# Row pitch and start offsets of the matmul moving operands in SBUF: wider rows for the normalised activations and FFN hidden tiles, spacer tiles, and a packed layout for the last FFN's input

A Trainium2 kernel in Tile, reviewed for correctness before it was run.

## The reference

~~~python
import math
import jax, jax.numpy as jnp
from jax import lax
import numpy as np
D_MODEL = 1024
BATCH = 1
SEQ = 256
DEPTH = 2
CHUNK = 64
N_META = 16
Q_BLOCK = 128
N_MIXERS = 3
NEG_INF = -1e30
REL_BUCKETS = 32
REL_MAX_DIST = 128
REL_HEADS = 16
D_FF = 2816
A_HEADS = 8
A_HD = 64
A_VD = 2 * A_HD
B_HEADS = 16
B_Q_RANK = 256
B_KV_RANK = 256
B_VD = 64
IDX_HEADS = 8
IDX_DIM = 64
TOPK_MAX = 256
C_Q_HEADS = 16
C_KV_HEADS = 2
C_GROUP = C_Q_HEADS // C_KV_HEADS
C_HD = 64
WINDOW = 128
WINDOW_CHUNKS = -(-WINDOW // CHUNK)
C_BEHIND = WINDOW_CHUNKS * CHUNK
kernel_name = "chunked_hybrid_diff_dsa_swa_macaron"
def _rms_norm(x, g=None, eps=1e-6):
    xf = x.astype(jnp.float32)
    y = xf * lax.rsqrt(jnp.mean(xf * xf, axis=-1, keepdims=True) + eps)
    if g is not None:
        y = y * g.astype(jnp.float32)
    return y.astype(x.dtype)
def _swiglu(x, wi, wo):
    a, b = jnp.split(x @ wi, 2, axis=-1)
    return (jax.nn.silu(a) * b) @ wo
def _chunk_id(p):
    return jnp.where(p < N_META, 0, 1 + (p - N_META) // CHUNK)
def _rel_bucket(rel):
    half = REL_BUCKETS // 2
    max_exact = half // 2
    n = jnp.abs(rel)
    large = max_exact + (jnp.log(jnp.maximum(n, 1).astype(jnp.float32) / max_exact)
                         / math.log(REL_MAX_DIST / max_exact) * (half - max_exact)).astype(jnp.int32)
    large = jnp.minimum(large, half - 1)
    return jnp.where(rel > 0, half, 0) + jnp.where(n < max_exact, n, large)
def _rel_bias(rel_bias, rel):
    return rel_bias[_rel_bucket(rel)]
def _to_blocks(a):
    b, s = a.shape[:2]
    return jnp.moveaxis(a.reshape(b, s // Q_BLOCK, Q_BLOCK, *a.shape[2:]), 1, 0)
def _from_blocks(a):
    nb, b = a.shape[:2]
    return jnp.moveaxis(a, 0, 1).reshape(b, nb * Q_BLOCK, *a.shape[3:])
def _diff_attention(h, pos, cid, w_in, qk_norm, lam, subln, lambda_init, rel_bias):
    bsz, t, _ = h.shape
    q, k, v = jnp.split(h @ w_in, [2 * A_HEADS * A_HD, 4 * A_HEADS * A_HD], axis=-1)
    q = _rms_norm(q.reshape(bsz, t, A_HEADS, 2, A_HD), qk_norm[0])
    k = _rms_norm(k.reshape(bsz, t, A_HEADS, 2, A_HD), qk_norm[1])
    v = v.reshape(bsz, t, A_HEADS, A_VD)
    lf = lam.astype(jnp.float32)
    lam_full = jnp.exp(jnp.dot(lf[0], lf[1])) - jnp.exp(jnp.dot(lf[2], lf[3])) + lambda_init
    scale = A_HD ** -0.5
    def block(qb, qpos):
        nq = qpos.shape[0]
        bias = _rel_bias(rel_bias, pos[None, :] - qpos[:, None])
        bias = bias.reshape(nq, t, 2, A_HEADS).transpose(2, 3, 0, 1)
        logits = jnp.einsum("bqhmd,bkhmd->bmhqk", qb, k).astype(jnp.float32) * scale + bias
        visible = cid[None, :] <= _chunk_id(qpos)[:, None]
        p = jax.nn.softmax(jnp.where(visible, logits, NEG_INF), axis=-1)
        pd = p[:, 0] - lam_full * p[:, 1]
        return jnp.einsum("bhqk,bkhe->bqhe", pd.astype(v.dtype), v)
    o_meta = block(q[:, :N_META], pos[:N_META])
    o_real = _from_blocks(lax.map(lambda a: block(*a),
                                  (_to_blocks(q[:, N_META:]), pos[N_META:].reshape(-1, Q_BLOCK))))
    o = jnp.concatenate([o_meta, o_real], axis=1)
    o = _rms_norm(o, subln) * (1.0 - lambda_init)
    return o.reshape(bsz, t, A_HEADS * A_VD)
def _dsa_attention(h, pos, cid, w_in, latent_norm, w_uq, q_norm, w_uv, rel_bias, k_sel):
    bsz, t, _ = h.shape
    c_q, c_kv, k_idx, w_idx = jnp.split(
        h @ w_in, [B_Q_RANK, B_Q_RANK + B_KV_RANK, B_Q_RANK + B_KV_RANK + IDX_DIM], axis=-1)
    c_q = _rms_norm(c_q, latent_norm[0])
    c_kv = _rms_norm(c_kv, latent_norm[1])
    q_abs, q_idx = jnp.split(c_q @ w_uq, [B_HEADS * B_KV_RANK], axis=-1)
    q_abs = _rms_norm(q_abs.reshape(bsz, t, B_HEADS, B_KV_RANK), q_norm)
    q_idx = q_idx.reshape(bsz, t, IDX_HEADS, IDX_DIM)
    k_idx = _rms_norm(k_idx)
    w_idx = w_idx * IDX_HEADS ** -0.5
    gather = jax.vmap(lambda src, idx: src[idx])
    def block(qa, qi, wi, qpos):
        cid_q = _chunk_id(qpos)
        act = jax.nn.relu(jnp.einsum("bqhd,bsd->bqhs", qi, k_idx) * IDX_DIM ** -0.5)
        score = jnp.einsum("bqh,bqhs->bqs", wi, act).astype(jnp.float32)
        score = jnp.where(cid[None, :] <= cid_q[:, None], score, NEG_INF)
        _, sel = lax.top_k(score, k_sel)
        kv = gather(c_kv, sel)
        valid = cid[sel] <= cid_q[None, :, None]
        bias = _rel_bias(rel_bias, pos[sel] - qpos[None, :, None])
        logits = (jnp.einsum("bqhr,bqkr->bqhk", qa, kv).astype(jnp.float32) * B_KV_RANK ** -0.5
                  + jnp.swapaxes(bias, -1, -2))
        p = jax.nn.softmax(jnp.where(valid[:, :, None, :], logits, NEG_INF), axis=-1)
        o_lat = jnp.einsum("bqhk,bqkr->bqhr", p.astype(kv.dtype), kv)
        o = jnp.einsum("bqhr,hrd->bqhd", o_lat, w_uv)
        return o.reshape(o.shape[0], o.shape[1], B_HEADS * B_VD)
    o_meta = block(q_abs[:, :N_META], q_idx[:, :N_META], w_idx[:, :N_META], pos[:N_META])
    o_real = _from_blocks(lax.map(lambda a: block(*a),
                                  (_to_blocks(q_abs[:, N_META:]), _to_blocks(q_idx[:, N_META:]),
                                   _to_blocks(w_idx[:, N_META:]), pos[N_META:].reshape(-1, Q_BLOCK))))
    return jnp.concatenate([o_meta, o_real], axis=1)
def _swa_attention(h, w_in, qk_norm, sinks, rel_bias):
    bsz, t, _ = h.shape
    q, k, v = jnp.split(h @ w_in, [C_Q_HEADS * C_HD, (C_Q_HEADS + C_KV_HEADS) * C_HD], axis=-1)
    q = _rms_norm(q.reshape(bsz, t, C_Q_HEADS, C_HD), qk_norm[0])
    k = _rms_norm(k.reshape(bsz, t, C_KV_HEADS, C_HD), qk_norm[1])
    v = v.reshape(bsz, t, C_KV_HEADS, C_HD)
    sink = sinks.astype(jnp.float32).reshape(C_KV_HEADS, C_GROUP, 1, 1)
    def attend(qb, kb, vb, qpos, kpos, visible):
        nq, nk = qb.shape[1], kb.shape[1]
        bias = _rel_bias(rel_bias, kpos[None, :] - qpos[:, None])
        bias = bias.transpose(2, 0, 1).reshape(C_KV_HEADS, C_GROUP, nq, nk)
        qg = qb.reshape(bsz, nq, C_KV_HEADS, C_GROUP, C_HD)
        logits = jnp.einsum("bqgjd,bkgd->bgjqk", qg, kb).astype(jnp.float32) * C_HD ** -0.5 + bias
        logits = jnp.where(visible, logits, NEG_INF)
        logits = jnp.concatenate([logits, jnp.broadcast_to(sink, logits.shape[:-1] + (1,))], axis=-1)
        p = jax.nn.softmax(logits, axis=-1)[..., :-1]
        o = jnp.einsum("bgjqk,bkgd->bqgjd", p.astype(vb.dtype), vb)
        return o.reshape(bsz, nq, C_Q_HEADS * C_HD)
    meta_pos = jnp.arange(N_META)
    o_meta = attend(q[:, :N_META], k[:, :N_META], v[:, :N_META], meta_pos, meta_pos,
                    jnp.ones((N_META, N_META), dtype=bool))
    pad = ((0, 0), (C_BEHIND, 0), (0, 0), (0, 0))
    k_pad = jnp.pad(k[:, N_META:], pad)
    v_pad = jnp.pad(v[:, N_META:], pad)
    band = Q_BLOCK + C_BEHIND
    def real_block(qb, blk):
        start = blk * Q_BLOCK
        fq = start + jnp.arange(Q_BLOCK)
        fk = start - C_BEHIND + jnp.arange(band)
        kb = jnp.concatenate([k[:, :N_META], lax.dynamic_slice_in_dim(k_pad, start, band, axis=1)], axis=1)
        vb = jnp.concatenate([v[:, :N_META], lax.dynamic_slice_in_dim(v_pad, start, band, axis=1)], axis=1)
        cq, ck = fq // CHUNK, fk // CHUNK
        in_window = ((fk[None, :] >= 0) & (ck[None, :] <= cq[:, None])
                     & (ck[None, :] >= cq[:, None] - WINDOW_CHUNKS))
        visible = jnp.concatenate([jnp.ones((Q_BLOCK, N_META), dtype=bool), in_window], axis=1)
        kpos = jnp.concatenate([meta_pos, N_META + fk])
        return attend(qb, kb, vb, N_META + fq, kpos, visible)
    nblk = (t - N_META) // Q_BLOCK
    o_real = _from_blocks(lax.map(lambda a: real_block(*a), (_to_blocks(q[:, N_META:]), jnp.arange(nblk))))
    return jnp.concatenate([o_meta, o_real], axis=1)
def setup_inputs(seed: int = 0) -> dict:
    key = jax.random.key(seed)
    ks = iter(jax.random.split(key, 32))
    f32 = jnp.float32
    n_a = len(range(0, DEPTH, N_MIXERS))
    n_b = len(range(1, DEPTH, N_MIXERS))
    n_c = len(range(2, DEPTH, N_MIXERS))
    def w(shape, fan_in):
        return jax.random.normal(next(ks), shape, f32) * fan_in ** -0.5
    def gain(shape):
        return 1.0 + 0.05 * jax.random.normal(next(ks), shape, f32)
    def rnd(shape, s):
        return s * jax.random.normal(next(ks), shape, f32)
    return {
        "x": jax.random.normal(next(ks), (BATCH, SEQ, D_MODEL), f32),
        "meta_tokens": rnd((N_META, D_MODEL), 1.0),
        "rel_bias": rnd((REL_BUCKETS, REL_HEADS), 0.5),
        "ln_ffn1": gain((DEPTH, D_MODEL)),
        "ffn1_wi": w((DEPTH, D_MODEL, 2 * D_FF), D_MODEL),
        "ffn1_wo": w((DEPTH, D_FF, D_MODEL), D_FF),
        "ln_mix": gain((DEPTH, D_MODEL)),
        "w_out": w((DEPTH, D_MODEL, D_MODEL), D_MODEL),
        "ln_ffn2": gain((DEPTH, D_MODEL)),
        "ffn2_wi": w((DEPTH, D_MODEL, 2 * D_FF), D_MODEL),
        "ffn2_wo": w((DEPTH, D_FF, D_MODEL), D_FF),
        "a_w_in": w((n_a, D_MODEL, 4 * A_HEADS * A_HD + A_HEADS * A_VD), D_MODEL),
        "a_qk_norm": gain((n_a, 2, A_HD)),
        "a_lambda": rnd((n_a, 4, A_HD), 0.1),
        "a_subln": gain((n_a, A_VD)),
        "b_w_in": w((n_b, D_MODEL, B_Q_RANK + B_KV_RANK + IDX_DIM + IDX_HEADS), D_MODEL),
        "b_latent_norm": gain((n_b, 2, B_KV_RANK)),
        "b_w_uq": w((n_b, B_Q_RANK, B_HEADS * B_KV_RANK + IDX_HEADS * IDX_DIM), B_Q_RANK),
        "b_q_norm": gain((n_b, B_KV_RANK)),
        "b_w_uv": w((n_b, B_HEADS, B_KV_RANK, B_VD), B_KV_RANK),
        "c_w_in": w((n_c, D_MODEL, (C_Q_HEADS + 2 * C_KV_HEADS) * C_HD), D_MODEL),
        "c_qk_norm": gain((n_c, 2, C_HD)),
        "c_sinks": rnd((n_c, C_Q_HEADS), 0.5),
    }
def reference(x, meta_tokens, rel_bias, ln_ffn1, ffn1_wi, ffn1_wo, ln_mix, w_out, ln_ffn2, ffn2_wi,
              ffn2_wo, a_w_in, a_qk_norm, a_lambda, a_subln, b_w_in, b_latent_norm, b_w_uq, b_q_norm,
              b_w_uv, c_w_in, c_qk_norm, c_sinks):
    bsz, s, d = x.shape
    k_sel = min(TOPK_MAX, s // 4)
    t = N_META + s
    pos = jnp.arange(t)
    cid = _chunk_id(pos)
    h = jnp.concatenate([jnp.broadcast_to(meta_tokens.astype(x.dtype), (bsz, N_META, d)), x], axis=1)
    for layer in range(DEPTH):
        h = h + 0.5 * _swiglu(_rms_norm(h, ln_ffn1[layer]), ffn1_wi[layer], ffn1_wo[layer])
        hn = _rms_norm(h, ln_mix[layer])
        kind, j = layer % N_MIXERS, layer // N_MIXERS
        if kind == 0:
            lambda_init = 0.8 - 0.6 * math.exp(-0.3 * layer)
            mix = _diff_attention(hn, pos, cid, a_w_in[j], a_qk_norm[j], a_lambda[j], a_subln[j],
                                  lambda_init, rel_bias)
        elif kind == 1:
            mix = _dsa_attention(hn, pos, cid, b_w_in[j], b_latent_norm[j], b_w_uq[j], b_q_norm[j],
                                 b_w_uv[j], rel_bias, k_sel)
        else:
            mix = _swa_attention(hn, c_w_in[j], c_qk_norm[j], c_sinks[j], rel_bias)
        h = h + mix @ w_out[layer]
        h = h + 0.5 * _swiglu(_rms_norm(h, ln_ffn2[layer]), ffn2_wi[layer], ffn2_wo[layer])
    return h[:, N_META:]
_drawn_inputs = setup_inputs
def setup_inputs(seed=0):
    import zlib
    import numpy as np
    out = dict(_drawn_inputs(seed))
    spreads = {}
    factors = {'a_lambda': 2.92, 'b_q_norm': 8.0}
    for name, (base, spread) in spreads.items():
        noise = np.random.default_rng([zlib.crc32(name.encode()), seed]).standard_normal(out[name].shape)
        drawn = base * np.exp(spread * noise) if base else spread * noise
        out[name] = __import__('jax').numpy.asarray(drawn.astype(out[name].dtype))
    for name, factor in factors.items():
        out[name] = (out[name] * factor).astype(out[name].dtype)
    return out
~~~

## The kernel before

This version passed the check below.

Parts that the change does not touch are left out, as marked.

~~~python
from contextlib import ExitStack
import numpy as np
import concourse.bass as bass
import concourse.bacc as bacc
import concourse.tile as tile
from concourse import act_sets
from concourse import mybir
from concourse.bass_utils import run_bass_kernel_spmd
F32 = mybir.dt.float32
F32R = mybir.dt.float32r
BF = mybir.dt.bfloat16
AF = mybir.ActivationFunctionType
OP = mybir.AluOpType
AX = mybir.AxisListType
PSUM = bass.MemoryType.PSUM
DRAM = bass.MemoryType.DRAM
D = 1024
KT = D // 128
SEQ = 256
NM = 16
T = NM + SEQ
DFF = 2816
FT = DFF // 128
EPS = 1e-6
NEG = -1e30
GONE = -3e38
LAMBDA_INIT = 0.2
AH = 8
BH = 16
IH = 8
NREL = 399
CH = 2048
WARM = 8
RAW = 3
PIECES = {1: 4, 2: 2}
LN_EXP = act_sets.set_names().index("natural_log_exp_and_others")
def weight_plan():
    plan = []
    for l in range(2):
        plan += [("w_ffn1_wi", l * FT + j, 2048) for j in range(FT)]
        plan += [("w_ffn1_wo", l * 16 + j, 1408) for j in range(16)]
        if l == 0:
            for h in range(AH):
                plan += [("w_qk", h, 2048), ("w_v", h, 1024)]
        else:
            plan += [("w_bq", 0, 2048), ("w_bi", 0, 1024), ("w_bkv", 0, 2048), ("w_uqi", 0, 1024)]
            plan += [("w_uqa", j, 2048) for j in range(4)] + [("w_uv", 0, 2048)]
        plan += [("w_out", l * 4 + j, 2048) for j in range(4)]
        plan += [("w_ffn2_wi", l * FT + j, 2048) for j in range(FT)]
        plan += [("w_ffn2_wo", l * 16 + j, 1408) for j in range(16)]
    return plan
def trunk(ctx, tc, d, out):
    nc = tc.nc
    PE, ACT, DVE, POOL = nc.tensor, nc.scalar, nc.vector, nc.gpsimd
    const = ctx.enter_context(tc.tile_pool(name="const", bufs=1))
    wraw = ctx.enter_context(tc.tile_pool(name="wraw", bufs=RAW))
    whi = ctx.enter_context(tc.tile_pool(name="whi", bufs=4))
    wlo = ctx.enter_context(tc.tile_pool(name="wlo", bufs=3))
    small = ctx.enter_context(tc.tile_pool(name="small", bufs=2))
    dram = ctx.enter_context(tc.tile_pool(name="dram", bufs=1, space=DRAM))
    ps = ctx.enter_context(tc.tile_pool(name="ps", bufs=1, space=PSUM))
    def psa():
        return ps.tile([128, 512], F32, name="pa", bufs=3)
    def psb():
        return ps.tile([128, 512], F32, name="pb", bufs=3)
    def psc():
        return ps.tile([128, 512], F32, name="pc", bufs=2)
    plan = weight_plan()
    class Stream:
        def __init__(self):
            self.raw, self.h, self.l, self.nd, self.nhi, self.nlo, self.at = {}, {}, {}, 0, 0, 0, -1
        def dma(self, upto):
            while self.nd < min(upto, len(plan)):
                i = self.nd
                name, idx, n = plan[i]
                r = wraw.tile([128, CH], F32, name="wr")
# ... lines 77 to 84 left out
        def hi(self, n=4):
            while self.nhi < min(self.at + 1 + n, len(plan)):
                i = self.nhi
                name, _, m = plan[i]
                w = whi.tile([128, CH], F32R, name="wh")
                p = self.pieces(i)
                for s in range(p):
                    c = slice(s * m // p, (s + 1) * m // p)
                    if name == "w_v":
                        DVE.tensor_copy(w[:, c], self.raw[i][:, c])
                    else:
                        ACT.copy(w[:, c], self.raw[i][:, c])
                self.h[i] = w
                self.nhi += 1
        def lo(self, n=3):
            while self.nlo < min(self.at + 1 + n, len(plan)):
# ... lines 101 to 104 left out
                w = wlo.tile([128, CH], F32R, name="wl")
                r = self.raw.pop(i)
                if plan[i][0] == "w_uv":
                    self.uv = r
                p = self.pieces(i)
                for s in range(p):
                    c = slice(s * m // p, (s + 1) * m // p)
                    DVE.tensor_tensor(w[:, c], r[:, c], self.h[i].bitcast(F32)[:, c], OP.subtract)
                self.l[i] = w
                self.nlo += 1
                self.dma(self.nlo + RAW)
        def next(self):
            self.at += 1
            return self.h.pop(self.at), self.l.pop(self.at)
        def ahead(self):
            self.lo()
# ... lines 121 to 123 left out
    def after(a, b):
        tc.add_manual_dep(a.ins, b.ins.name,
# ... lines 126 to 134 left out
    with tc.tile_pool(name="warm", bufs=1) as wp:
        warm = wp.tile([128, 512], BF, name="warm")
# ... lines 137 to 140 left out
    h = const.tile([128, KT, T], F32, name="h")
    gn = const.tile([128, 80], F32, name="gn")
    r0 = wraw.tile([128, CH], F32, name="wr")
# ... lines 144 to 150 left out
    cst = const.tile([128, 256], F32, name="cst")
    nc.gpsimd.dma_start(cst, d["consts"])
    ident, blk64 = cst[:, 0:128], cst[:, 128:256]
    once = ExitStack()
    oncep = once.enter_context(tc.tile_pool(name="once", bufs=1))
    lamt = oncep.tile([128, 256], F32, name="lamt")
    nc.gpsimd.dma_start(lamt, bass.AP(tensor=d["lam"].tensor, offset=d["lam"].offset,
                                      ap=[[0, 128], [1, 256]]))
    rbt = oncep.tile([32, 16], F32, name="rbt")
    nc.gpsimd.dma_start(rbt, d["rel_bias"])
    oht = oncep.tile([32, 400], F32, name="oht")
    nc.gpsimd.dma_start(oht, d["onehot"])
    ones_d = const.tile([128, 128], F32, name="ones_d")
    POOL.memset(ones_d, 1.0 / D)
    epst = const.tile([128, 1], F32, name="epst")
    POOL.memset(epst, EPS)
    epsq = const.tile([128, 1], F32, name="epsq")
    POOL.memset(epsq, 256 * EPS)
    def ln(i):
        return lambda k: gn[:, 8 * i + k:8 * i + k + 1]
    X = dict(h=const.tile([128, KT, T], F32R, name="xh"), l=const.tile([128, KT, T], F32R, name="xl"))
    acc = const.tile([128, T], F32, name="acc")
    R = const.tile([128, T], F32, name="R")
    def split(hi, lo, src):
        ACT.copy(hi, src)
        DVE.tensor_tensor(lo, src, hi.bitcast(F32), OP.subtract)
    def prep_x(k, g, c0=0):
        c = slice(c0, T)
        xh, xl = X["h"], X["l"]
        ACT.activation(xh[:, k, c], h[:, k, c], AF.Copy, scale=g(k))
        DVE.scalar_tensor_tensor(xl[:, k, c], h[:, k, c], g(k), xh.bitcast(F32)[:, k, c],
                                 op0=OP.mult, op1=OP.subtract)
    def prep_s(k, c0=0):
        c = slice(c0, T)
        if k == 0:
            ACT.activation(acc[:, c], h[:, k, c], AF.Square)
        else:
            sq = small.tile([128, T], F32, name="sq")
            ACT.activation(sq[:, c], h[:, k, c], AF.Square)
            DVE.tensor_tensor(acc[:, c], acc[:, c], sq[:, c], OP.add)
    def rsqrt(dst, src, t=None, load=None, eps=epst):
        p = src.shape[0]
        i = ACT.activation(dst, src, AF.Ln, bias=eps[0:p])
        if load is not None:
            after(i, load)
        ACT.activation(dst, dst, AF.Exp, scale=-0.5)
        if t is not None:
            DVE.tensor_tensor(t, dst, dst, OP.mult)
            DVE.scalar_tensor_tensor(t, src, EPS, t, op0=OP.add, op1=OP.mult)
            DVE.tensor_scalar(t, t, -0.5, 1.5, op0=OP.mult, op1=OP.add)
            DVE.tensor_tensor(dst, dst, t, OP.mult)
    def rstd(psum_tile, c0=0):
        c = slice(c0, T)
        PE.matmul(psum_tile[:, c], ones_d, acc[:, c], start=True, stop=True)
        load = log_exp_tables()
        t = small.tile([128, T], F32, name="sq")
        rsqrt(R[:, c], psum_tile[:, c], t[:, c], load)
    def mm3(ps, wh, wl, bh, bl, start, stop):
        PE.matmul(ps, wh, bh, start=start, stop=False)
        PE.matmul(ps, wh, bl, start=False, stop=False)
        PE.matmul(ps, wl, bh, start=False, stop=stop)
    wh0 = whi.tile([128, CH], F32R, name="wh")
    wl0 = wlo.tile([128, CH], F32R, name="wl")
    for k in range(KT):
        c = slice(256 * k, 256 * k + 256)
        prep_x(k, ln(0))
        ACT.copy(wh0[:, c], r0[:, c])
        DVE.tensor_tensor(wl0[:, c], r0[:, c], wh0.bitcast(F32)[:, c], OP.subtract)
    ws.h[0], ws.l[0] = wh0, wl0
    ws.nhi = ws.nlo = 1
# ... lines 221 to 223 left out
    ws.hi(3)
    for k in range(KT):
        prep_s(k)
    W = const.tile([128, 16, T], F32, name="W")
    def build_bias(ps):
        PE.matmul(ps[0:16, 0:400], rbt, oht, start=True, stop=True)
        f = oncep.tile([16, 400], F32, name="frel")
        ACT.copy(f, ps[0:16, 0:400])
        fd = dram.tile([16, 16, 400], F32, name="fd")
        nc.gpsimd.dma_start(fd, f[:, None, :].to_broadcast([16, 16, 400]))
        for a in range(8):
            src = bass.AP(tensor=fd.tensor, offset=fd.offset + 127 - 16 * a,
                          ap=[[399, 16], [6400, 16], [1, T]])
            nc.gpsimd.dma_start(W[16 * a:16 * a + 16], src)
        POOL.memset(W[0:64, :, 208:T], NEG)
    def evac_h(mt, ps, half, g, c0):
        c = slice(c0, T)
        if half:
            DVE.scalar_tensor_tensor(h[:, mt, c], ps[:, c], 0.5, h[:, mt, c], op0=OP.mult, op1=OP.add)
        else:
            DVE.tensor_tensor(h[:, mt, c], ps[:, c], h[:, mt, c], OP.add)
        if g is None:
            nc.sync.dma_start(out[:, mt, :], h[:, mt, c])
        else:
            prep_x(mt, g, c0)
            prep_s(mt, c0)
    def ffn(g_next, c0=0, extra=None, first=0):
        c = slice(c0, T)
        with tc.tile_pool(name="act", bufs=1) as actp, tc.tile_pool(name="ev", bufs=2) as ev:
            ah = actp.tile([128, FT, T], F32R, name="ah")
            al = actp.tile([128, FT, T], F32R, name="al")
            ub = {}
            def act_lo(j):
                DVE.tensor_tensor(al[:, j, c], ub.pop(j)[:, c], ah.bitcast(F32)[:, j, c], OP.subtract)
            def evac(j, pa, pb):
                t = ev.tile([128, T], F32, name="t")
                s = ev.tile([128, T], F32, name="s")
                b = ev.tile([128, T], F32, name="b")
                DVE.tensor_tensor(t[:, c], pa[:, c], R[:, c], OP.mult)
                last_silu.append(ACT.activation(s[:, c], t[:, c], AF.Silu))
                DVE.tensor_tensor(b[:, c], pb[:, c], R[:, c], OP.mult)
                ws.ahead()
                if j:
                    act_lo(j - 1)
                DVE.tensor_tensor(b[:, c], s[:, c], b[:, c], OP.mult)
                ACT.copy(ah[:, j, c], b[:, c])
                ub[j] = b
            pairs = {}
            for j in range(FT):
                wh, wl = ws.next()
                pa, pb = psa(), psb()
                for k in range(KT):
                    for m, ps in ((0, pa), (1, pb)):
                        s = slice((2 * k + m) * 128, (2 * k + m + 1) * 128)
                        mm3(ps[:, c], wh[:, s], wl[:, s], X["h"][:, k, c], X["l"][:, k, c],
                            k == 0, k == KT - 1)
                pairs[j] = pa, pb
                if j == first:
                    rstd(psc(), c0)
                    if extra:
                        extra(psc())
                if j >= first:
                    for i in sorted(pairs):
                        evac(i, *pairs.pop(i))
            act_lo(FT - 1)
            for mt in range(KT):
                ps = psc()
                for half in range(2):
                    wh, wl = ws.next()
                    for kk in range(11):
                        f = half * 11 + kk
                        s = slice(kk * 128, kk * 128 + 128)
                        mm3(ps[:, c], wh[:, s], wl[:, s], ah[:, f, c], al[:, f, c], f == 0, f == FT - 1)
                    if half == 0:
                        ws.ahead()
                evac_h(mt, ps, True, g_next, c0)
                ws.ahead()
    def diff_attention():
        with tc.tile_pool(name="da", bufs=2) as da, tc.tile_pool(name="dp", bufs=1) as dp:
            ones_v = dp.tile([128, 128], F32, name="ones_v")
            POOL.memset(ones_v, 1.0 / 128)
            blk_r = dp.tile([128, 128], F32R, name="blk_r")
            POOL.tensor_copy(blk_r, blk64)
            dots = dp.tile([128, 8], F32, name="dots")
            scr = dp.tile([128, 64], F32, name="scr")
            nlam = dp.tile([128, 1], F32, name="nlam")
            gk = dp.tile([128, 2], F32, name="gk")
            oh = dp.tile([128, AH, T], F32R, name="oh")
            ol = dp.tile([128, AH, T], F32R, name="ol")
            vpad, vts, mpad, pds = [], [], [], []
            for i in range(2):
                v = dp.tile([128, 384], F32, name=f"vpad{i}")
                POOL.memset(v[:, T:384], 0.0)
                vpad.append(v)
                m = dp.tile([128, 128], F32, name=f"mpad{i}")
                POOL.memset(m, 0.0)
                mpad.append(m)
                p = dp.tile([128, 2, 384], F32, name=f"pd{i}")
# ... lines 322 to 325 left out
            def setup():
                for i in range(2):
                    DVE.scalar_tensor_tensor(scr, lamt[:, 128 * i:128 * i + 64], 1.0,
                                             lamt[:, 128 * i + 64:128 * i + 128],
                                             op0=OP.mult, op1=OP.mult, accum_out=dots[:, i:i + 1])
                ACT.activation(dots[:, 2:4], dots[:, 0:2], AF.Exp)
                DVE.scalar_tensor_tensor(nlam, dots[:, 3:4], -LAMBDA_INIT, dots[:, 2:3],
                                         op0=OP.add, op1=OP.subtract)
                DVE.tensor_tensor(gk[:, 0:1], gn[:, 48:49], gn[:, 49:50], OP.mult)
                DVE.tensor_scalar(gk[:, 0:1], gk[:, 0:1], 0.125, None, op0=OP.mult)
                DVE.tensor_scalar(gk[:, 1:2], gn[:, 50:51], 1.0 - LAMBDA_INIT, None, op0=OP.mult)
            ps1, pj = psb, psa
            def proj_qk(i):
                wh, wl = ws.next()
                ps = (psc(), psc()) if i == 1 else (pj(), pj())
                for m in range(2):
                    for k in range(KT):
                        s = slice((2 * k + m) * 128, (2 * k + m + 1) * 128)
                        mm3(ps[m][:, :T], wh[:, s], wl[:, s], X["h"][:, k, :], X["l"][:, k, :], k == 0, k == KT - 1)
                    if i == 0 and m == 0:
                        rstd(ps1())
                st[i] = dict(ps=ps)
            def square(src, sb, m, hs, ls, ts):
                hi = da.tile([128, T], F32R, name=f"sh{m}")
                lo = da.tile([128, T], F32R, name=f"sl{m}")
                t = da.tile([128, T], F32, name=f"st{m}")
                ACT.activation(hi, src, AF.Square)
                POOL.tensor_tensor(t, sb, sb, OP.mult)
                POOL.tensor_tensor(lo, t, hi.bitcast(F32), OP.subtract)
                hs.append(hi)
                ls.append(lo)
                ts.append(t)
            def evac_qk(i):
                ps = st[i].pop("ps")
                qk = da.tile([128, 2, T], F32, name="qk")
                st[i]["sq"] = [], [], []
                for m in range(2):
                    DVE.tensor_tensor(qk[:, m, :], ps[m][:, :T], R, OP.mult)
                    square(qk[:, m, :], qk[:, m, :], m, *st[i]["sq"])
                st[i]["qk"] = qk
            def proj_v(i):
                wh, wl = ws.next()
                ps = pj()
                for k in range(KT):
                    s = slice(k * 128, k * 128 + 128)
                    mm3(ps[:, :T], wh[:, s], wl[:, s], X["h"][:, k, :], X["l"][:, k, :], k == 0, k == KT - 1)
                DVE.tensor_tensor(vpad[i % 2][:, 0:T], ps[:, :T], R, OP.mult)
            def norm_mm(i):
                e = st[i]
                ps = pj(), pj()
                for m in range(2):
                    PE.matmul(ps[m][:, :T], blk_r, e["sq"][0][m], start=True, stop=False)
                    PE.matmul(ps[m][:, :T], blk_r, e["sq"][1][m], start=False, stop=True)
                e["nps"] = ps
            def norm_fin(i):
                e = st[i]
                ps = e.pop("nps")
                rr = e["sq"][2]
                qkn = da.tile([128, 2, T], F32, name="qkn")
                for m in range(2):
                    rsqrt(rr[m], ps[m][:, :T])
                DVE.tensor_tensor(qkn[:, 0, :], e["qk"][:, 0, :], rr[0], OP.mult)
                DVE.scalar_tensor_tensor(qkn[:, 1, :], e["qk"][:, 1, :], gk[:, 0:1], rr[1],
                                         op0=OP.mult, op1=OP.mult)
                e["qkn"] = qkn
            def v_t(i):
# ... lines 392 to 395 left out
                vt = da.tile([128, 384], F32, name="vt", bufs=3)
                ACT.copy(vt, ps[:, 0:384])
                st[i]["vt"] = vt
            def logits(i):
# ... lines 400 to 409 left out
                pt = da.tile([128, 2, 416], F32, name="p", bufs=2)
                sd = da.tile([128, 16], F32, name="sd", bufs=3)
                mt = da.tile([16, 2, NM], F32, name="mt", bufs=3)
                ms = da.tile([16, 8], F32, name="ms", bufs=3)
                e.update(p=pt, sd=sd, mt=mt, ms=ms)
                for m in range(2):
                    hb = m * AH + i
                    DVE.tensor_tensor_reduce(out=pt[:, m, 0:272], in0=ps[m][:, 0:272], in1=W[:, hb, :],
                                             scale=1.0, scalar=-3.0e38, op0=OP.add, op1=OP.max,
                                             accum_out=sd[:, m:m + 1])
                    DVE.tensor_tensor_reduce(out=pt[:, m, 272:416], in0=ps[m][:, 272:416],
                                             in1=W[:, hb, 128:272], scale=1.0, scalar=-3.0e38,
                                             op0=OP.add, op1=OP.max, accum_out=sd[:, 2 + m:3 + m])
                DVE.tensor_scalar(sd[:, 4:8], sd[:, 0:4], -1.0, None, op0=OP.mult)
                for m in range(2):
                    ACT.activation(pt[:, m, 0:272], pt[:, m, 0:272], AF.Exp, bias=sd[:, 4 + m:5 + m],
# ... lines 426 to 430 left out
                DVE.tensor_reduce(out=ms[:, 0:2], in_=mt, axis=AX.X, op=OP.max)
                DVE.tensor_tensor(mt, mt, ms[:, 0:2].unsqueeze(2).to_broadcast([16, 2, NM]), OP.subtract)
                ACT.activation(mt, mt, AF.Exp)
            def soft_fin(i):
                e = st[i]
                pt, sd, mt, ms = e["p"], e["sd"], e["mt"], e["ms"]
                DVE.reciprocal(sd[:, 12:16], sd[:, 8:12])
                DVE.tensor_scalar(sd[:, 8:10], sd[:, 13:16:2], nlam, None, op0=OP.mult)
                ACT.activation(pt[:, 1, 0:272], pt[:, 1, 0:272], AF.Copy, scale=sd[:, 8:9])
                ACT.activation(pt[:, 1, 272:416], pt[:, 1, 272:416], AF.Copy, scale=sd[:, 9:10])
                DVE.tensor_reduce(out=ms[:, 2:4], in_=mt, axis=AX.X, op=OP.add)
                DVE.reciprocal(ms[:, 4:6], ms[:, 2:4])
                DVE.tensor_scalar(ms[:, 6:7], ms[:, 5:6], nlam[0:16], None, op0=OP.mult)
                DVE.tensor_scalar(mt[:, 0, :], mt[:, 0, :], ms[:, 4:5], None, op0=OP.mult)
                DVE.scalar_tensor_tensor(mpad[i % 2][0:16, 0:16], mt[:, 1, :], ms[:, 6:7], mt[:, 0, :],
                                         op0=OP.mult, op1=OP.add)
# ... lines 447 to 451 left out
            def p_t(i):
# ... lines 453 to 460 left out
                pta = da.tile([128, 528], F32, name="pta")
                ACT.copy(pta[:, NM:528], pa)
                ACT.copy(pta[:, 0:NM], pb[:, 0:NM])
                st[i]["pta"] = pta
            def av(i):
# ... lines 466 to 471 left out
                o = da.tile([128, T], F32, name="o")
                so = da.tile([128, T], F32, name="so")
                ACT.activation(so, ps[:, :T], AF.Square)
                ACT.copy(o, ps[:, :T])
                e["o"], e["so"] = o, so
            def subln_mm(i):
# ... lines 478 to 481 left out
            def subln_fin(i):
                e = st.pop(i)
                so, o = e["so"], e["o"]
                rsqrt(so, e["sps"][:, :T])
                DVE.scalar_tensor_tensor(o, o, gk[:, 1:2], so, op0=OP.mult, op1=OP.mult)
                split(oh[:, i, :], ol[:, i, :], o)
            def wout_part(ps, w, m, k0, k1):
                wh, wl = w
                for k in range(k0, k1):
                    s = slice((2 * k + m) * 128, (2 * k + m + 1) * 128)
                    mm3(ps[:, :T], wh[:, s], wl[:, s], oh[:, k, :], ol[:, k, :], k == 0, k == KT - 1)
            for i in range(AH):
                proj_qk(i)
# ... lines 495 to 526 left out
            w0 = ws.next()
            g = [pj(), pj(), None, None]
            soft_fin(n - 1)
            wout_part(g[0], w0, 0, 0, 5)
# ... lines 531 to 545 left out
            for mt in range(4):
                wout_part(g[mt], (w0, w1)[mt // 2], mt % 2, 7, 8)
                if mt == 1:
                    ws.lo(1)
                evac_h(mt, g[mt], False, ln(2), 0)
            ws.ahead()
            for grp in (2, 3):
                w = ws.next()
                for m in range(2):
                    ps = pj()
                    wout_part(ps, w, m, 0, 8)
                    evac_h(2 * grp + m, ps, False, ln(2), 0)
                ws.ahead()
    def dsa():
        q0 = NM
        Q = slice(q0, T)
        with tc.tile_pool(name="sa", bufs=2) as sa, tc.tile_pool(name="sp", bufs=1) as sp, \
                ExitStack() as late:
            early = ExitStack()
            se = early.enter_context(tc.tile_pool(name="se", bufs=1))
            ones_r = sp.tile([128, 128], F32, name="ones_r")
            POOL.memset(ones_r, 1.0 / 256)
            sel = sp.tile([128, 2, T], F32, name="sel")
# ... lines 569 to 571 left out
            hsel = sp.tile([128, 4, 32], F32, name="hsel")
# ... lines 573 to 579 left out
            def proj(ps, w, m, cs, nm):
                wh, wl = w
                for k in range(KT):
                    s = slice((nm * k + m) * 128, (nm * k + m + 1) * 128)
                    mm3(ps, wh[:, s], wl[:, s], X["h"][:, k, cs], X["l"][:, k, cs], k == 0, k == KT - 1)
            A = slice(0, T)
            w = ws.next()
            cq = se.tile([128, 2, SEQ], F32, name="cq")
            sq = se.tile([128, 2, T], F32, name="sqa")
            pq = ps1(), ps1()
            proj(pq[0][:, :SEQ], w, 0, Q, 2)
            rstd(ps1())
            proj(pq[1][:, :SEQ], w, 1, Q, 2)
            ws.ahead()
            for m in range(2):
                DVE.tensor_tensor(cq[:, m, :], pq[m][:, :SEQ], R[:, Q], OP.mult)
                ACT.activation(sq[:, m, :SEQ], cq[:, m, :], AF.Square)
            w = ws.next()
            pi = ps1()
            proj(pi[:, :T], w, 0, A, 1)
            ws.ahead()
            ki = se.tile([128, T], F32, name="ki")
            sk = se.tile([64, T], F32, name="sk")
# ... lines 603 to 605 left out
            ckv = se.tile([128, 2, T], F32, name="ckv")
            sq2 = se.tile([128, 2, T], F32, name="sqb")
# ... lines 608 to 610 left out
            for m in range(2):
                PE.matmul(pn[:, :SEQ], ones_r, sq[:, m, :SEQ], start=m == 0, stop=m == 1)
            rq = se.tile([128, T], F32, name="rq")
            rsqrt(rq[:, :SEQ], pn[:, :SEQ])
            cqh = sp.tile([128, 2, SEQ], F32R, name="cqh")
            cql = sp.tile([128, 2, SEQ], F32R, name="cql")
            for m in range(2):
                DVE.scalar_tensor_tensor(cq[:, m, :], cq[:, m, :], gn[:, 52 + m:53 + m], rq[:, :SEQ],
                                         op0=OP.mult, op1=OP.mult)
            for m in range(2):
# ... lines 621 to 623 left out
            kin = se.tile([128, T], F32, name="kin")
            rk1 = se.tile([64, T], F32, name="rk1")
            rsqrt(rk1, pn2[0:64, :T], sk)
            DVE.tensor_tensor(kin[0:64], ki[0:64], rk1, OP.mult)
            ACT.copy(kin[64:128], kin[0:64])
            proj(pk[1][:, :T], w, 1, A, 2)
            for m in range(2):
# ... lines 631 to 634 left out
            qi = se.tile([128, 4, SEQ], F32, name="qi")
            for m in range(4):
                ps = ps1()
                for k in range(2):
                    s = slice((2 * m + k) * 128, (2 * m + k + 1) * 128)
                    mm3(ps[:, :SEQ], w[0][:, s], w[1][:, s], cqh[:, k, :], cql[:, k, :], k == 0, k == 1)
                ACT.activation(qi[:, m, :], ps[:, :SEQ], AF.Copy, scale=0.125)
            ws.ahead()
            wt = se.tile([128, 2, 8], F32, name="wt")
            pt = ps1()
            for b in range(2):
                PE.transpose(pt[:, 8 * b:8 * b + 8], ki[64:72, 16 + 128 * b:144 + 128 * b], ident[64:72, 64:72])
            ACT.activation(wt, pt[:, 0:16].rearrange("p (b e) -> p b e", b=2), AF.Copy, scale=float(IH ** -0.5))
            pn = ps1()
            for m in range(2):
                PE.matmul(pn[:, :T], ones_r, sq2[:, m, :], start=m == 0, stop=m == 1)
            rk = se.tile([128, T], F32, name="rk")
            rsqrt(rk, pn[:, :T])
            ckh = sp.tile([128, 2, T], F32R, name="ckh")
            ckl = sp.tile([128, 2, T], F32R, name="ckl")
            ckg = sp.tile([128, 2, T], F32, name="ckg")
# ... lines 656 to 661 left out
            V = sp.tile([128, 2, 1024], F32, name="V")
            VB = sp.tile([80, 512], F32, name="VB")
            vparts = [(kt, c, half) for kt, c in ((0, 0), (1, 144)) for half in range(2)]
            def v_part16():
# ... lines 666 to 671 left out
                for half in range(2):
                    ACT.copy(VB[64 * half:64 * half + 16, :], ps[64 * half:64 * half + 16, :])
            def v_part(kt, c, half, w):
                ps = ps1()
# ... lines 676 to 681 left out
                e = slice(512 * half, 512 * half + 512)
                ACT.copy(V[:, kt, e], ps)
            qa0 = const.tile([128, KT, T], F32, name="xh").rearrange("p k t -> p (k t)")
            qas = {hh: qa0[:, 512 * hh:512 * hh + 512] for hh in range(4)}
            psum_s = psa()
            sqs = {}
            def q_abs(hh, w):
                ps = psb()
                for m in range(2):
                    for k in range(2):
                        s = slice((4 * (hh % 4) + 2 * m + k) * 128, (4 * (hh % 4) + 2 * m + k + 1) * 128)
                        mm3(ps[:, m * SEQ:(m + 1) * SEQ], w[0][:, s], w[1][:, s], cqh[:, k, :], cql[:, k, :],
                            k == 0, k == 1)
                s1 = sa.tile([128, 2 * SEQ], F32, name="s1")
                ACT.activation(s1, ps, AF.Square)
                s2 = sa.tile([128, SEQ], F32, name="s2", bufs=5)
                (POOL if hh < 12 else DVE).tensor_tensor(s2, s1[:, :SEQ], s1[:, SEQ:], OP.add)
                sqs[hh] = s2
                if hh < 8:
                    ACT.copy(qas[hh], ps)
                else:
                    DVE.tensor_copy(qas[hh], ps)
            def ssum(j):
                for g in range(4):
                    PE.matmul(psum_s[32 * g:32 * g + 32, :SEQ], hsel[:, j, :], sqs.pop(4 * j + g),
                              start=j == 0, stop=j == 3)
            def score(i):
                for b, kc in ((0, W0), (1, W1)):
# ... lines 710 to 714 left out
                    for e in range(2):
                        r = se.tile([128, T], F32, name="r", bufs=3)
# ... lines 717 to 724 left out
            for m in range(2):
                ACT.activation(ckg[:, m, :], ckv[:, m, :], AF.Copy, scale=gn[:, 56 + m:57 + m])
            ck16 = sp.tile([128, 2, NM], F32, name="ck16")
            POOL.tensor_copy(ck16, ckv[:, :, 128:144])
            early.close()
            sv = late.enter_context(tc.tile_pool(name="sv", bufs=2))
            m8 = sp.tile([128, 2, 8], F32, name="m8")
# ... lines 732 to 737 left out
            qa = sv.tile([128, BH - 4, 2 * SEQ], F32, name="qa", bufs=1)
# ... lines 739 to 754 left out
            ss = sp.tile([128, SEQ], F32, name="ss")
            ACT.copy(ss, psum_s[:, :SEQ])
            pt = psb()
            for b in range(2):
                PE.transpose(pt[:, 128 * b:128 * b + 128], ss[:, 128 * b:128 * b + 128], ident)
            rh = sp.tile([128, 2, 4, 4], F32, name="rh")
            rsqrt(rh, pt[:, 0:256].rearrange("p (b g j) -> p b g j", b=2, g=4)[:, :, :, 0:4], eps=epsq)
            o_h = const.tile([128, KT, T], F32R, name="xh")[:, :, :SEQ]
            o_l = const.tile([128, KT, T], F32R, name="xl")[:, :, :SEQ]
# ... lines 764 to 766 left out
            def comb(i):
                cb = sa.tile([128, 416], F32, name="cb", bufs=3)
# ... lines 769 to 771 left out
            def logits(i):
                cb = cbs.pop(i)
                ps = psc()
                for k in range(2):
# ... lines 776 to 780 left out
                p = sa.tile([128, 416], F32, name="p", bufs=4)
                sd = sa.tile([128, 8], F32, name="sd", bufs=4)
                for b, c in ((1, B1), (0, B0)):
                    DVE.scalar_tensor_tensor(p[:, c], ps[:, c], rh[:, b, i % 4, i // 4:i // 4 + 1], cb[:, c],
                                             op0=OP.mult, op1=OP.add)
                    DVE.tensor_reduce(out=sd[:, b:b + 1], in_=p[:, c], axis=AX.X, op=OP.max)
                DVE.tensor_scalar(sd[:, 2:4], sd[:, 0:2], -1.0, None, op0=OP.mult)
                for b, c in ((1, B1), (0, B0)):
                    ACT.activation(p[:, c], p[:, c], AF.Exp, bias=sd[:, 2 + b:3 + b], accum_out=sd[:, 4 + b:5 + b])
                st[i] = p, sd
            def soft_fin(i):
                p, sd = st[i]
                DVE.reciprocal(sd[:, 6:8], sd[:, 4:6])
                for b, c in ((1, B1), (0, B0)):
                    DVE.tensor_scalar(p[:, c], p[:, c], sd[:, 6 + b:7 + b], None, op0=OP.mult)
            def p_t(i):
                p, _ = st[i]
# ... lines 798 to 804 left out
                pta = sa.tile([128, 384], F32, name="pta")
                ptb = sa.tile([80, 256], F32, name="ptb")
                ACT.copy(pta, pa[:, 0:384])
                ACT.copy(ptb[o, :], pb[0:16, 0:256])
                st[i] = (pta, ptb)
            def av(i):
                pta, ptb = st.pop(i)
                if i % 2 == 0:
                    st["o"] = ps1()
# ... lines 814 to 826 left out
                if i + 2 < n:
                    comb(i + 2)
                logits(i)
                if i == 0:
                    v_part(*vparts[1], w)
                    v_part(*vparts[2], w)
                    v_part(*vparts[3], w)
                if i == 1:
                    v_part16()
                if i == 3:
                    ws.ahead()
                if i >= 2:
                    p_t(i - 2)
                if i >= 1:
                    soft_fin(i - 1)
                if i >= 3:
                    av(i - 3)
            x2 = const.tile([128, 16, T], F32R, name="W")
            X["h"], X["l"] = x2[:, 0:KT, :], x2[:, KT:16, :]
            def wout_part(ps, w, m, k0, k1):
                wh, wl = w
                for k in range(k0, k1):
                    s = slice((2 * k + m) * 128, (2 * k + m + 1) * 128)
                    mm3(ps[:, Q], wh[:, s], wl[:, s], o_h[:, k, :], o_l[:, k, :], k == 0, k == KT - 1)
            soft_fin(n - 1)
            w0 = ws.next()
            g = [psc(), None, None, None]
            p_t(n - 2)
            wout_part(g[0], w0, 0, 0, 6)
            av(n - 3)
            p_t(n - 1)
            g[1] = psc()
            wout_part(g[1], w0, 1, 0, 6)
            av(n - 2)
            av(n - 1)
            w1 = ws.next()
            g[2] = psc()
            wout_part(g[2], w1, 0, 0, 6)
            g[3] = ps1()
            ws.hi(1)
            wout_part(g[3], w1, 1, 0, 6)
            for mt in range(4):
                wout_part(g[mt], (w0, w1)[mt // 2], mt % 2, 6, 8)
                if mt == 1:
                    ws.lo(1)
                evac_h(mt, g[mt], False, ln(5), q0)
            ws.ahead()
            for grp in (2, 3):
                w = ws.next()
                for m in range(2):
                    ps = psc()
                    wout_part(ps, w, m, 0, 8)
                    evac_h(2 * grp + m, ps, False, ln(5), q0)
                ws.ahead()
    ffn(ln(1), extra=build_bias, first=1)
    diff_attention()
    once.close()
    ffn(ln(3))
    ffn(ln(4))
    dsa()
    ffn(None, c0=NM)
def _layout(inp):
    f = np.float32
    a = {k: np.asarray(v) for k, v in inp.items()}
    d = {}
    def pairs(w):
        n = w.shape[1] // 256
        return w.reshape(KT, 128, n, 2, 128).transpose(2, 1, 0, 3, 4).reshape(n, 128, KT * 256)
    hT = np.concatenate([a["meta_tokens"], a["x"][0]], axis=0).T
    d["hT"] = hT.reshape(KT, 128, T).transpose(1, 0, 2)
    for s in ("ffn1", "ffn2"):
        wi = a[s + "_wi"].reshape(2, KT, 128, 2, FT, 128)
        d[f"w_{s}_wi"] = wi.transpose(0, 4, 2, 1, 3, 5).reshape(2 * FT, 128, 2048)
        wo = a[s + "_wo"].reshape(2, 2, 11, 128, KT, 128)
        d[f"w_{s}_wo"] = wo.transpose(0, 4, 1, 3, 2, 5).reshape(32, 128, 1408)
    aw = a["a_w_in"][0]
    qk = np.stack([aw[:, :1024].reshape(D, AH, 128), aw[:, 1024:2048].reshape(D, AH, 128)], axis=2)
    d["w_qk"] = pairs(qk.reshape(D, 2048))
    d["w_v"] = aw[:, 2048:].reshape(KT, 128, AH, 128).transpose(2, 1, 0, 3).reshape(AH, 128, 1024)
    d["w_out"] = np.concatenate([pairs(a["w_out"][0]), pairs(a["w_out"][1])], axis=0)
    bw = a["b_w_in"][0]
    d["w_bq"] = pairs(bw[:, 0:256])
    d["w_bkv"] = pairs(bw[:, 256:512])
    bi = np.zeros((D, 128), f)
    bi[:, :72] = bw[:, 512:584]
    d["w_bi"] = bi.reshape(KT, 128, 128).transpose(1, 0, 2).reshape(1, 128, 1024)
    uq = a["b_w_uq"][0]
    d["w_uqi"] = uq[:, 4096:].reshape(2, 128, 4, 128).transpose(1, 2, 0, 3).reshape(1, 128, 1024)
# ... lines 915 to 917 left out
    for i, (n, l) in enumerate((("ln_ffn1", 0), ("ln_mix", 0), ("ln_ffn2", 0),
                                ("ln_ffn1", 1), ("ln_mix", 1), ("ln_ffn2", 1))):
        g[:, 8 * i:8 * i + 8] = a[n][l].reshape(KT, 128).T
    g[:, 48] = np.tile(a["a_qk_norm"][0, 0], 2)
    g[:, 49] = np.tile(a["a_qk_norm"][0, 1], 2)
# ... lines 923 to 936 left out
    for j in range(NREL):
        rel = j - 271
        n = abs(rel)
        b = n if n < 8 else 7 + sum(n >= e for e in edges)
        oh[b + (16 if rel > 0 else 0), j] = 1.0
    d["onehot"] = oh
    return {k: np.ascontiguousarray(v) for k, v in d.items()}
def build(shapes):
    nc = bacc.Bacc("TRN2", target_bir_lowering=False, num_devices=1)
    d = {k: nc.dram_tensor(k, s, F32, kind="ExternalInput").ap() for k, s in shapes.items()}
    out = nc.dram_tensor("out_0_dram", (128, KT, SEQ), F32, kind="ExternalOutput").ap()
# ... lines 948 to 950 left out
def kernel(**inputs):
# ... lines 952 to 954 left out
    o = r.results[0]["out_0_dram"]
    return np.ascontiguousarray(o.transpose(2, 1, 0).reshape(1, SEQ, D))
~~~

## The change

The change makes every row of the split activations that TensorE streams (`xh`, `xl`, `ah`, `al`) start on a regular SBUF boundary. The row pitch goes from 272 to 320 floats, and small spacer tiles move the bases into place. For the last FFN, where the meta tokens are no longer needed, rows are packed to 256 floats, and its input reuses the `W` slot from element 48 with a column origin kept in `X["o"]`. The arithmetic and the order of instructions are meant to stay the same.

~~~diff
--- before.py
+++ after.py
@@ -28,8 +28,10 @@
 AH = 8
 BH = 16
 IH = 8
 NREL = 399
+XS = 320
+AS = (320, 320, 320, 256)
 CH = 2048
 WARM = 8
 RAW = 3
 PIECES = {1: 4, 2: 2}
@@ -167,19 +169,21 @@
     epsq = const.tile([128, 1], F32, name="epsq")
     POOL.memset(epsq, 256 * EPS)
     def ln(i):
         return lambda k: gn[:, 8 * i + k:8 * i + k + 1]
-    X = dict(h=const.tile([128, KT, T], F32R, name="xh"), l=const.tile([128, KT, T], F32R, name="xl"))
+    const.tile([128, 16], F32, name="pad0")
+    X = dict(h=const.tile([128, KT, XS], F32R, name="xh"), l=const.tile([128, KT, XS], F32R, name="xl"), o=0)
+    const.tile([128, 48], F32, name="pad1")
     acc = const.tile([128, T], F32, name="acc")
     R = const.tile([128, T], F32, name="R")
     def split(hi, lo, src):
         ACT.copy(hi, src)
         DVE.tensor_tensor(lo, src, hi.bitcast(F32), OP.subtract)
     def prep_x(k, g, c0=0):
         c = slice(c0, T)
-        xh, xl = X["h"], X["l"]
-        ACT.activation(xh[:, k, c], h[:, k, c], AF.Copy, scale=g(k))
-        DVE.scalar_tensor_tensor(xl[:, k, c], h[:, k, c], g(k), xh.bitcast(F32)[:, k, c],
+        xh, xl, xc = X["h"], X["l"], slice(c0 - X["o"], T - X["o"])
+        ACT.activation(xh[:, k, xc], h[:, k, c], AF.Copy, scale=g(k))
+        DVE.scalar_tensor_tensor(xl[:, k, xc], h[:, k, c], g(k), xh.bitcast(F32)[:, k, xc],
                                  op0=OP.mult, op1=OP.subtract)
     def prep_s(k, c0=0):
         c = slice(c0, T)
         if k == 0:
@@ -246,16 +250,19 @@
             nc.sync.dma_start(out[:, mt, :], h[:, mt, c])
         else:
             prep_x(mt, g, c0)
             prep_s(mt, c0)
-    def ffn(g_next, c0=0, extra=None, first=0):
+    def ffn(i, g_next, c0=0, extra=None, first=0):
         c = slice(c0, T)
+        ac = slice(0, T - c0)
+        xc = slice(c0 - X["o"], T - X["o"])
         with tc.tile_pool(name="act", bufs=1) as actp, tc.tile_pool(name="ev", bufs=2) as ev:
-            ah = actp.tile([128, FT, T], F32R, name="ah")
-            al = actp.tile([128, FT, T], F32R, name="al")
+            actp.tile([128, 32 if i == 0 else 16], F32, name="pad2")
+            ah = actp.tile([128, FT, AS[i]], F32R, name="ah")
+            al = actp.tile([128, FT, AS[i]], F32R, name="al")
             ub = {}
             def act_lo(j):
-                DVE.tensor_tensor(al[:, j, c], ub.pop(j)[:, c], ah.bitcast(F32)[:, j, c], OP.subtract)
+                DVE.tensor_tensor(al[:, j, ac], ub.pop(j)[:, c], ah.bitcast(F32)[:, j, ac], OP.subtract)
             def evac(j, pa, pb):
                 t = ev.tile([128, T], F32, name="t")
                 s = ev.tile([128, T], F32, name="s")
                 b = ev.tile([128, T], F32, name="b")
@@ -265,36 +272,36 @@
                 ws.ahead()
                 if j:
                     act_lo(j - 1)
                 DVE.tensor_tensor(b[:, c], s[:, c], b[:, c], OP.mult)
-                ACT.copy(ah[:, j, c], b[:, c])
+                ACT.copy(ah[:, j, ac], b[:, c])
                 ub[j] = b
             pairs = {}
             for j in range(FT):
                 wh, wl = ws.next()
                 pa, pb = psa(), psb()
                 for k in range(KT):
                     for m, ps in ((0, pa), (1, pb)):
                         s = slice((2 * k + m) * 128, (2 * k + m + 1) * 128)
-                        mm3(ps[:, c], wh[:, s], wl[:, s], X["h"][:, k, c], X["l"][:, k, c],
+                        mm3(ps[:, c], wh[:, s], wl[:, s], X["h"][:, k, xc], X["l"][:, k, xc],
                             k == 0, k == KT - 1)
                 pairs[j] = pa, pb
                 if j == first:
                     rstd(psc(), c0)
                     if extra:
                         extra(psc())
                 if j >= first:
-                    for i in sorted(pairs):
-                        evac(i, *pairs.pop(i))
+                    for n in sorted(pairs):
+                        evac(n, *pairs.pop(n))
             act_lo(FT - 1)
             for mt in range(KT):
                 ps = psc()
                 for half in range(2):
                     wh, wl = ws.next()
                     for kk in range(11):
                         f = half * 11 + kk
                         s = slice(kk * 128, kk * 128 + 128)
-                        mm3(ps[:, c], wh[:, s], wl[:, s], ah[:, f, c], al[:, f, c], f == 0, f == FT - 1)
+                        mm3(ps[:, c], wh[:, s], wl[:, s], ah[:, f, ac], al[:, f, ac], f == 0, f == FT - 1)
                     if half == 0:
                         ws.ahead()
                 evac_h(mt, ps, True, g_next, c0)
                 ws.ahead()
@@ -340,9 +347,9 @@
                 ps = (psc(), psc()) if i == 1 else (pj(), pj())
                 for m in range(2):
                     for k in range(KT):
                         s = slice((2 * k + m) * 128, (2 * k + m + 1) * 128)
-                        mm3(ps[m][:, :T], wh[:, s], wl[:, s], X["h"][:, k, :], X["l"][:, k, :], k == 0, k == KT - 1)
+                        mm3(ps[m][:, :T], wh[:, s], wl[:, s], X["h"][:, k, 0:T], X["l"][:, k, 0:T], k == 0, k == KT - 1)
                     if i == 0 and m == 0:
                         rstd(ps1())
                 st[i] = dict(ps=ps)
             def square(src, sb, m, hs, ls, ts):
@@ -367,9 +374,9 @@
                 wh, wl = ws.next()
                 ps = pj()
                 for k in range(KT):
                     s = slice(k * 128, k * 128 + 128)
-                    mm3(ps[:, :T], wh[:, s], wl[:, s], X["h"][:, k, :], X["l"][:, k, :], k == 0, k == KT - 1)
+                    mm3(ps[:, :T], wh[:, s], wl[:, s], X["h"][:, k, 0:T], X["l"][:, k, 0:T], k == 0, k == KT - 1)
                 DVE.tensor_tensor(vpad[i % 2][:, 0:T], ps[:, :T], R, OP.mult)
             def norm_mm(i):
                 e = st[i]
                 ps = pj(), pj()
@@ -840,10 +847,13 @@
                 if i >= 1:
                     soft_fin(i - 1)
                 if i >= 3:
                     av(i - 3)
-            x2 = const.tile([128, 16, T], F32R, name="W")
-            X["h"], X["l"] = x2[:, 0:KT, :], x2[:, KT:16, :]
+            x2 = const.tile([128, 17, SEQ], F32R, name="W").rearrange("p k t -> p (k t)")
+            n2 = KT * SEQ
+            X["h"] = x2[:, 48:n2 + 48].rearrange("p (k t) -> p k t", t=SEQ)
+            X["l"] = x2[:, n2 + 48:2 * n2 + 48].rearrange("p (k t) -> p k t", t=SEQ)
+            X["o"] = NM
             def wout_part(ps, w, m, k0, k1):
                 wh, wl = w
                 for k in range(k0, k1):
                     s = slice((2 * k + m) * 128, (2 * k + m + 1) * 128)
@@ -877,15 +887,15 @@
                     ps = psc()
                     wout_part(ps, w, m, 0, 8)
                     evac_h(2 * grp + m, ps, False, ln(5), q0)
                 ws.ahead()
-    ffn(ln(1), extra=build_bias, first=1)
+    ffn(0, ln(1), extra=build_bias, first=1)
     diff_attention()
     once.close()
-    ffn(ln(3))
-    ffn(ln(4))
+    ffn(1, ln(3))
+    ffn(2, ln(4))
     dsa()
-    ffn(None, c0=NM)
+    ffn(3, None, c0=NM)
 def _layout(inp):
     f = np.float32
     a = {k: np.asarray(v) for k, v in inp.items()}
     d = {}
~~~

## The check

The check is the build for the chip, then a run in the instruction-level simulator with its race detector on. The run must end, and the outputs must be finite and agree with the reference within bounds. The ways it can end:

A. it passes
B. a data race: two accesses to the same memory (SBUF, PSUM or DRAM) that nothing orders, a PSUM bank conflict among them
C. a semaphore race: a wait that different increments can meet, or an increment or clear that is not ordered with a wait and can change what the wait sees
D. deadlock or hang: instructions wait on each other for ever, whether the build finds the cycle, the simulator stops, or the run times out
E. NaN or inf turns up in an output or on the way
F. wrong values: finite, but they differ from the reference by more than the check allows
G. a read of memory that was never written or still holds another tile's data, or an access out of bounds
H. the build refuses the kernel: no space, an operand or instruction that the hardware rules do not allow, or a check of the builder such as low-precision accumulation
I. the chip stops the program with an error

## The review, before the run

**SBUF space (least trusted).** Sizes are bytes per partition, with small tiles rounded up.
- `const` grows by 2·8·48·4 = 3072 for `xh` and `xl`, plus 64 + 192 for `pad0` and `pad1`. It comes to about 51008.
- Weight pools take 10·8192 = 81920 and `small` takes 2176, so the base is about 135104. `once` adds 4288 until `once.close()`.
- FFN 0: 139392 + 128 + 2·22·320·4 (56320) + `ev` 6528 ≈ 202.4 kB.
- Diff attention: 139392 + `dp` ≈ 29120 + `da` ≈ 42370 ≈ 210.9 kB.
- DSA: 135104 + `sp` ≈ 25410 + `sa` ≈ 26240 + `qa` 24576 ≈ 211.3 kB.

The SBUF page of the Trainium skill gives about 208 KiB usable on trn2, which is 212992. The tightest phase keeps roughly 1.6 kB. The old version already needed about 208.0 kB there, so a 192 KiB limit is ruled out. The `se` phase is smaller, at about 209.3 kB. A tile in a line left out would be the danger, but the visible allocations account for the names used.

**Spacer tiles.** `pad0`, `pad1` and `pad2` are never written or read. They only reserve space, and no later tile of the same tag waits on them. If they got no space, only alignment would change. The numbers look like a deliberate layout. `pad2` differs for FFN 0 because `once` is still open.

**Slot reuse with different sizes.** `xh` is first [128, 8, 320]. Later `qa0`, `o_h` and `o_l` use [128, 8, 272] under the same tags, which fits the larger slot. `x2` is 17·256 = 4352 floats, exactly the size of `W` (16·272). `X["h"]` covers 48..2096 and `X["l"]` covers 2096..4144, so they are disjoint and in bounds. The order against the last reads of `W` comes from the tile release, as before.

**Column origin.**
- While `o=0`, `prep_x` writes 0:272 and `ffn` reads `xc` = 0:272.
- DSA's `proj` takes 16:272 or 0:272 of the 320-wide rows and runs before `X` is replaced.
- After `X["o"] = NM`, `evac_h(..., ln(5), q0)` writes `slice(16-16, 272-16)` = 0:256.
- `ffn(3, None, c0=NM)` computes the same `xc`, 0:256, against `ps[:, 16:272]`. All eight `k` rows are written in full before it reads them.

**Unwritten columns.** Columns 272..319 of `xh`, `xl`, `ah` and `al` never receive data. Full-row reads would hit unwritten columns or mismatch the PSUM width. `proj_qk` and `proj_v` now use `0:T`, and `ffn` uses `xc` and `ac`. The remaining `[:, k, :]` reads in the lines shown are on `oh`/`ol` (still 272 wide), `o_h`/`o_l` (sliced to 256) and `cqh`/`cql` (256).

**Hidden tiles.** `ac` = 0:272 for FFNs 0 to 2 and 0:256 for FFN 3, where `AS[3]` is 256. `act_lo`, `ACT.copy(ah[:, j, ac], b[:, c])` and the second matmul use equal widths.

**Python scope.** `ffn` now has a parameter `i`. The inner loop that used `i` became `n`, and `AS[i]` and the pad are evaluated before it.

**Views and dtypes.** Rearranging a slice and a same-size `bitcast(F32)` are already used in the kernel. Starts are whole floats.

**Races, semaphores, PSUM.** No instruction, engine, bank or `start`/`stop` flag changes. Dependencies still come from tile accesses on the same slots, and `X` keeps its single buffer with the same readers and writers.

**Numerics.** The same values are split, multiplied and summed in the same order.

Chances: A 89%, B 1%, C 0.5%, D 1%, E 0.5%, F 1%, G 1.5%, H 5%, I 0.5%.

Forecast: A

## The result

The version passed the check.

## An earlier try

An earlier version of this change produced NaN or inf:

~~~text
NonfiniteError: pb_2622 has 34816 nan elements, 70.83333333333334%
~~~

From that version to this one:

~~~diff
--- before.py
+++ after.py
@@ -370,21 +370,19 @@
                     DVE.tensor_tensor(qk[:, m, :], ps[m][:, :T], R, OP.mult)
                     square(qk[:, m, :], qk[:, m, :], m, *st[i]["sq"])
                 st[i]["qk"] = qk
             def proj_v(i):
                 wh, wl = ws.next()
                 ps = pj()
                 for k in range(KT):
                     s = slice(k * 128, k * 128 + 128)
                     mm3(ps[:, :T], wh[:, s], wl[:, s], X["h"][:, k, 0:T], X["l"][:, k, 0:T], k == 0, k == KT - 1)
-                v = da.tile([128, T], F32, name="v")
-                DVE.tensor_tensor(v, ps[:, :T], R, OP.mult)
-                st[i]["v"] = v
+                DVE.tensor_tensor(vpad[i % 2][:, 0:T], ps[:, :T], R, OP.mult)
             def norm_mm(i):
                 e = st[i]
                 ps = pj(), pj()
                 for m in range(2):
                     PE.matmul(ps[m][:, :T], blk_r, e["sq"][0][m], start=True, stop=False)
                     PE.matmul(ps[m][:, :T], blk_r, e["sq"][1][m], start=False, stop=True)
                 e["nps"] = ps
             def norm_fin(i):
                 e = st[i]
~~~

## Which parts matter

Each of these was run through the same check:

- the change without its part at lines 269 to 278 (from `ACT.copy(ah[:, j, c], b[:, c])`) of the kernel before: was refused by the build ("IndexError: slice (Some(16), Some(272), None) for dimension 2 is out of range [0, 256] for [128, 8, 256] /   line 963, in kernel: nc = build({k: v.shape for k, v in d.items()}) /   line 959, in build: trunk(ctx, tc, d, out)")

## Why

The change keeps the instruction sequence and alters only where operands sit in SBUF. Two things must therefore be checked: that every reader uses the same columns as the writer, and that each new shape fits its slot.

**Column origin.** Token columns 16..271 of `h` and PSUM now map to columns 0..255 of the last FFN's input. `prep_x` writes through `slice(c0 - X["o"], T - X["o"])`. With `c0=16` and `X["o"] = NM` that is 0:256. `ffn(3, None, c0=NM)` computes the same `xc` and multiplies into `ps[:, 16:272]`, so both widths are 256.

The run with a part left out decides this place. Without lines 269 to 278 of the kernel before, the build stopped with a slice 16..272 "out of range [0, 256] for [128, 8, 256]". Of the buffers sliced by `c` in that range, `X["h"]` and `X["l"]` have eight rows of 256 at that point; `ah` has 22. The failing access is therefore the old `X["h"][:, k, c]` in the first FFN matmul, which is line 278 in that range. The range also holds `ACT.copy(ah[:, j, c], b[:, c])`. On FFN 3 that would overrun a row of `ah` in the same way, but the build stopped earlier, so that half was not run on its own.

**Hidden tiles.** `act_lo`, the `ACT.copy` and the second matmul all use `ac`. It is 0:272 in FFNs 0 to 2 and 0:256 in FFN 3, where `AS[3]` is 256. Producer and consumer agree.

**Unwritten row tails.** Columns 272..319 of the 320-wide rows get no data. `proj_qk` and `proj_v` read `0:T`. An old `[:, k, :]` there would have paired a 320-column operand, with 48 columns that get no data, with a 272-column output (not run).

**The `W` slot.** `x2` has 17·256 = 4352 elements, the same as 16·272. `X["h"]` takes 48..2095 and `X["l"]` takes 2096..4143, so they are disjoint and end inside the slot. Had the tile been 16 rows of 256, `X["l"]` would have ended past 4096 (not run). The release of the old `W` tile orders these writes after its last reads, as in the version before.

**The V buffer.** The earlier try shows a dependency that the column change does not touch. There `proj_v` wrote a fresh tile `v` instead of `vpad[i % 2][:, 0:T]`. Setup zeroes only `v[:, T:384]`, so columns 0..271 of `vpad` stayed unwritten.

The tool counted 34816 NaN elements, 70.83 per cent of what was checked in a `pb` tile. That is 128·272 out of 128·384, and 384 is the width that `ACT.copy(vt, ps[:, 0:384])` reads from a tile of 512 columns. Three 128×128 transposes of `vpad` give exactly this: two full blocks plus 16·128 from the third. The reader, `v_t`, is in lines left out, so that link is inferred from the count. The passing version keeps the direct write into `vpad`.

**Scope.** The new parameter `i` is used for `pad2` and `AS[i]` before any loop runs, so renaming the inner loop variable to `n` is tidy rather than essential.

**Not settled.** The build accepted the sizes, but no run shows the exact margin left. The earlier try, which held another `[128, T]` tag `v` in `da`, was built as well. Nothing shows whether the never-written spacers `pad0`, `pad1` and `pad2` really occupy space, or whether the new pitch and offsets save time.

## On a chip

The pass does not say whether the wider pitch and shifted starts speed up the matmul stream on a chip; no timing is shown. The Trainium skill's page "SBUF — State Buffer" requires starts at multiples of the element size, and by the code every new start is a whole number of 4-byte elements, so that rule does not hang on the spacers landing where intended.

## The review in hindsight

The forecast of A was right. The deciding step was pairing each writer's columns with its reader's: `prep_x` at 0:256 against `xc` at 0:256 and `ps[:, 16:272]`, then listing the remaining `[:, k, :]` reads to close the unwritten tails. The run with lines 269 to 278 left out broke at exactly that pairing, on an eight-row, 256-wide view.

The ranking was not an error, since the space sums could not be fully checked against the lines left out, but it can be questioned. SBUF space was named the place that deserves the least trust, on sums partly estimated across lines left out. The column origin, where a missed conversion stopped the build, came fourth in order. The diff itself shows that origin spread over `prep_x`, `ffn` and `X["o"] = NM`, so it could have been put first. The review is not to blame for passing over the `vpad` write, which this change does not touch.

## What to carry to other kernels

When a change gives a buffer its own row pitch or column origin, list every slice of that buffer and check that writer and reader columns and PSUM widths agree for each call. A slice left in the old coordinates was refused by the build here because it ran out of range; a slice that stays in range would not be refused for that reason. When a result moves to another tile, confirm that the tile the consumer reads is still written in full: here the simulator reported NaN, and the count matched the unwritten width of a buffer with only its padding zeroed.
